# A change to a kernel

A Trainium2 kernel in Tile for eight cores. Each change is traced through the code before it is run; then its result is given, and at the end why.

## The inputs

From the reference program:

~~~python
D_MODEL = 1024
BATCH = 1
SEQ = 1024
DEPTH = 1
GRID_W = 64
CTX_LEN = 256
D_MIX = D_MODEL
D_CONV = D_MIX // 2
CONV_HEADS = 8
CONV_HEAD_DIM = D_CONV // CONV_HEADS
D_CONV_H = (CONV_HEADS // 2) * CONV_HEAD_DIM
D_SSM = D_MIX - D_CONV
SSM_GROUP = 16
SSM_GROUPS = D_SSM // SSM_GROUP
SSM_STATE = 64
D_IN = 3 * D_CONV + D_SSM
D_FF = 2816
N_MOD = 9
EPS = 1e-6
DT_MIN = 1e-3
DT_MAX = 1e-1
kernel_name = "hymba_style_conv_s5_macaron_dit_block"
_drawn_inputs = setup_float32
def setup_float32(seed: int = 0) -> dict:
    key = jax.random.key(0)
    ks = iter(jax.random.split(key, 40))
    f32 = jnp.float32
    def nrm(shape, scale):
        return scale * jax.random.normal(next(ks), shape, f32)
    def gain(shape):
        return 1.0 + nrm(shape, 0.05)
    L = DEPTH
    G, P, H = SSM_GROUPS, SSM_STATE, SSM_GROUP
    return {
        'x': nrm((BATCH, SEQ, D_MODEL), 1.0),
        'c': nrm((BATCH, D_MODEL), 1.0),
        'ctx': nrm((BATCH, CTX_LEN, D_MODEL), 1.0),
        'c_ctx': nrm((D_MODEL,), 1.0),
        'w_ada': nrm((L, D_MODEL, N_MOD * D_MODEL), 0.5 * D_MODEL ** -0.5),
        'b_ada': nrm((L, N_MOD * D_MODEL), 0.02),
        'ffn1_g_pre': gain((L, D_MODEL)),
        'ffn1_g_post': gain((L, D_MODEL)),
        'ffn1_w_gu': nrm((L, D_MODEL, 2 * D_FF), D_MODEL ** -0.5),
        'ffn1_w_down': nrm((L, D_FF, D_MODEL), D_FF ** -0.5),
        'mix_g_pre': gain((L, D_MODEL)),
        'mix_g_post': gain((L, D_MODEL)),
        'w_in': nrm((L, D_MODEL, D_IN), D_MODEL ** -0.5),
        'conv_w': nrm((L, 3, D_CONV), 3 ** -0.5),
        'ssm_lam_re': -0.5 + nrm((L, 2, G, P), 0.01),
        'ssm_lam_im': math.pi * jnp.arange(P, dtype=f32) + nrm((L, 2, G, P), 0.01),
        'ssm_log_dt': jax.random.uniform(next(ks), (L, 2, G), f32, math.log(DT_MIN), math.log(DT_MAX)),
        'ssm_b_re': nrm((L, 2, G, P, H), H ** -0.5),
        'ssm_b_im': nrm((L, 2, G, P, H), H ** -0.5),
        'ssm_c_re': nrm((L, 2, G, H, P), 0.5),
        'ssm_c_im': nrm((L, 2, G, H, P), 0.5),
        'ssm_d': nrm((L, D_SSM), 0.5),
        'w_glu': nrm((L, D_SSM, D_SSM), D_SSM ** -0.5),
        'b_glu': nrm((L, D_SSM), 0.02),
        'w_out': nrm((L, D_MIX, D_MODEL), D_MIX ** -0.5),
        'ffn2_g_pre': gain((L, D_MODEL)),
        'ffn2_g_post': gain((L, D_MODEL)),
        'ffn2_w_gu': nrm((L, D_MODEL, 2 * D_FF), D_MODEL ** -0.5),
        'ffn2_w_down': nrm((L, D_FF, D_MODEL), D_FF ** -0.5),
    }
def setup_float32(seed=0):
    import zlib
    import numpy as np
    out = dict(_drawn_inputs(seed))
    spreads = {}
    factors = {'ctx': 173.64,
     'c_ctx': 41.032,
     'ffn1_g_pre': 4.784,
     'ffn1_g_post': 6.721,
     'mix_g_post': 3.53,
     'ssm_lam_re': 200.0,
     'b_glu': 55.137,
     'ffn2_g_pre': 5.712,
     'ffn2_g_post': 7.574,
     'w_glu': 2.683,
     'ssm_lam_im': 3.648,
     'ssm_log_dt': 4.189,
     'ssm_b_re': 4.015,
     'ssm_b_im': 3.853,
     'ssm_c_re': 4.018,
     'ssm_c_im': 4.025}
    for name, (base, spread) in spreads.items():
        noise = np.random.default_rng([zlib.crc32(name.encode()), seed]).standard_normal(out[name].shape)
        drawn = base * np.exp(spread * noise) if base else spread * noise
        out[name] = jnp.asarray(drawn.astype(out[name].dtype))
    for name, factor in factors.items():
        out[name] = (out[name] * factor).astype(out[name].dtype)
    return out
def setup_inputs():
    return {k: jnp.asarray(v).astype(jnp.bfloat16) for k, v in setup_float32(0).items()}
~~~

## The kernel

This version passes the check below. Parts that the changes do not touch are left out, as marked.

~~~python
import math
import concourse.bass as bass
from concourse import mybir
from concourse.replica_groups import get_hbm_peer
BF = mybir.dt.bfloat16
F32 = mybir.dt.float32
I32 = mybir.dt.int32
AF = mybir.ActivationFunctionType
ALU = mybir.AluOpType
POOL = mybir.EngineType.Pool
P = 128
GROUPS = [list(range(8))]
EPS = 1e-6
# ... lines 14 to 16 left out
NX, NC = 128, 32
NT = NX + NC
# ... lines 19 to 36 left out
class Kernel:
    def __init__(self, tc, ins, outs, pool, psum):
        self.tc, self.nc, self.ins, self.out = tc, tc.nc, ins, outs[0]
        self.pool, self.psum = pool, psum
        self.flip = 0
    def sb(self, shape, dtype, name, tag=None, bufs=1):
        if tag is None:
            return self.pool.tile(shape, dtype, name=name)
        return self.pool.tile(shape, dtype, name=name, tag=tag, bufs=bufs)
    def ps(self, shape, dtype, tag):
        return self.psum.tile(shape, dtype, name="ps_" + tag, tag=tag)
    def exchange(self, out, src, kind, pattern):
        with self.tc.collective(replica_groups=GROUPS, shared_outs=[out], sems=1) as cc:
            inc = cc.remote_dma_broadcast_einops(out, src, remote_sem=cc.sems[0], **{kind: pattern})
            cc.wait_inc(cc.sems[0], inc, acquire=[out])
    def to_peer(self, pairs, stream):
        tc = self.tc
        with tc.collective(replica_groups=GROUPS, shared_outs=[o for o, _ in pairs], sems=len(pairs), stream=stream) as cc:
            for arm in tc.SwitchCoreId([POOL], n=128):
                peer = get_hbm_peer(arm.pa)
                for (o, src), sem in zip(pairs, cc.sems):
                    cc.remote_dma(o, src, remote_sem=sem, pid=peer.peer_pid, routing_id=peer.peer_routing_id, dma_engine_mask=peer.peer_dma_mask)
            for (o, _), sem in zip(pairs, cc.sems):
                cc.wait_inc(sem, 16, acquire=[o])
    def rsqrt(self, v, shape, name, out=None):
        nc = self.nc
        y = self.sb(shape, F32, name + "_y")[:]
        t = self.sb(shape, F32, name + "_t")[:]
        nc.vector.tensor_scalar(out=y.bitcast(I32), in0=v.bitcast(I32), scalar1=1, scalar2=None, op0=ALU.arith_shift_right)
        nc.vector.tensor_scalar(out=y.bitcast(I32), in0=y.bitcast(I32), scalar1=-1.0, scalar2=float(0x5F3759DF), op0=ALU.mult, op1=ALU.add)
        for _ in range(2):
            nc.vector.scalar_tensor_tensor(out=t, in0=y, scalar=-0.5, in1=y, op0=ALU.mult, op1=ALU.mult)
            nc.vector.tensor_tensor(out=t, in0=t, in1=v, op=ALU.mult)
            nc.vector.scalar_tensor_tensor(out=y, in0=t, scalar=1.5, in1=y, op0=ALU.add, op1=ALU.mult)
        return y
    def evac(self, out, in_):
        self.flip ^= 1
        if self.flip:
            self.nc.scalar.copy(out=out, in_=in_)
        else:
            self.nc.vector.tensor_copy(out=out, in_=in_)
    def rms_scale(self, out, sums):
        t = self.sb([P, NT], F32, "rms", "rms", 2)[:, 0 : out.shape[-1]]
        self.nc.scalar.activation(out=t, in_=sums, func=AF.Sqrt, scale=1.0 / 1024.0, bias=self.eps[:])
        with self.nc.allow_low_precision(reason="the scale multiplies bf16 activations"):
            self.nc.vector.reciprocal(out=out, in_=t)
# ... lines 83 to 96 stand in the diff
    def load_down(self, name, after=None):
        src = self.ins[name][0].rearrange("(f p) c -> p f c", p=P)
        tiles = []
        for i, (a, b) in enumerate(((0, 6), (6, 11))):
            w = self.sb([P, b - a, 1024], BF, name + str(i), "wd%d" % i)
            if i == 0:
                self.hold(w[0:1, 0, 0:1], after)
# ... lines 104 to 115 stand in the diff
            pg = self.ps([P, m], F32, "g")
            for k in range(8):
                nc.tensor.matmul(pg[:], lhsT=w[:, k, 0, cs], rhs=rhs(k, j), start=k == 0, stop=k == 7)
            pu = self.ps([P, m], F32, "u")
            for k in range(8):
                nc.tensor.matmul(pu[:], lhsT=w[:, k, 1, cs], rhs=rhs(k, j), start=k == 0, stop=k == 7)
# ... lines 122 to 127 stand in the diff
        py = self.ps([P, 2, cols.stop - cols.start], F32, "y")
        for i in range(2):
            d = 2 * j + i
            for f in range(11):
                w = wd[0][:, f] if f < 6 else wd[1][:, f - 6]
                self.nc.tensor.matmul(py[:, i, :], lhsT=w[:, d * 128 : (d + 1) * 128], rhs=act[:, f, cols], start=f == 0, stop=f == 10)
        return py
    def down(self, act, cols, wd, half):
        py = self.ps([P, 512], F32, "y")
        for f in range(11):
            w = wd[0][:, f] if f < 6 else wd[1][:, f - 6]
            self.nc.tensor.matmul(py[:], lhsT=act[:, f, cols], rhs=w[:, half * 512 : half * 512 + 512], start=f == 0, stop=f == 10)
        return py
    def add_normed(self, y, gp, x, name, next_norm):
        nc, sb = self.nc, self.sb
        V = nc.vector
        ss = sb([P, 4], F32, name + "_ss")
# ... lines 145 to 148 left out
        for i in range(2):
            sqj = sb([P, 512], BF, name + "_sq", "A", 4)
            nc.scalar.activation(out=sqj[:], in_=ys[1 - i], func=AF.Square, accum_out=ss[:, 1 - i : 2 - i])
            V.tensor_tensor(out=z[:, i], in0=ys[i], in1=gp[:, 512 * i : 512 * i + 512], op=ALU.mult)
        V.tensor_tensor(out=ss[:, 0:1], in0=ss[:, 0:1], in1=ss[:, 1:2], op=ALU.add)
        self.rms_scale(r[:, 0:1], ss[:, 0:1])
        for i in range(2):
            V.scalar_tensor_tensor(out=o[:, i], in0=z[:, i], scalar=r[:, 0:1], in1=x[:, 512 * i : 512 * i + 512], op0=ALU.mult, op1=ALU.add)
            if next_norm:
                sqj = sb([P, 512], BF, name + "_sq", "A", 4)
                nc.scalar.activation(out=sqj[:], in_=o[:, i], func=AF.Square, accum_out=ss[:, 2 + i : 3 + i])
        if not next_norm:
            return o
        V.tensor_tensor(out=ss[:, 2:3], in0=ss[:, 2:3], in1=ss[:, 3:4], op=ALU.add)
        self.rms_scale(r[:, 1:2], ss[:, 2:3])
        return o, r[:, 1:2]
    def spread(self, col, name, tag):
        bc = self.sb([P, 8, P], BF, name, tag)
        self.nc.gpsimd.tensor_copy(out=bc[:], in_=col.unsqueeze(2).to_broadcast([P, 8, P]))
        return bc
    def row_of(self, bc, ident, name):
        nc = self.nc
        o = self.sb([P, 1024], BF, name)
        for half in range(2):
            ps = self.ps([P, 4, P], F32, "u")
            for k in range(4):
                nc.tensor.matmul(ps[:, k, :], lhsT=bc[:, 4 * half + k, :], rhs=ident, start=True, stop=True)
# ... lines 176 to 182 stand in the diff
        tc, nc, ins, sb = self.tc, self.nc, self.ins, self.sb
        V = nc.vector
        pid = nc.sync.partition_id()
        hf = pid & 1
        gpid = nc.gpsimd.partition_id()
# ... lines 188 to 194 stand in the diff
        self.eps = sb([P, 1], F32, "eps")
        V.memset(self.eps[:], EPS)
        warm = sb([P, 1], F32, "warm")
        nc.scalar.activation(out=warm[:], in_=self.ones[:, 0:1], func=AF.Silu)
        vec = sb([P, P], BF, "vec")
        dtr = sb([4, 2], BF, "dtr")
        wada = sb([P, 9216], BF, "wada", "wada")[:].rearrange("p (g k c) -> p g k c", k=8, g=3)
        wa = ins["w_ada"][0].rearrange("(k p) c -> p k c", p=P)
# ... lines 203 to 208 stand in the diff
        nc.sync.dma_start(out=xp[:], in_=ins["x"][0, bass.ds(hf * -128 + 128, 128), :])
        nc.sync.dma_start(out=cc[0:32, :], in_=ins["ctx"][0, bass.ds(hf * 32, 32), :])
        nc.sync.dma_start(out=cc[32:64, :], in_=ins["ctx"][0, bass.ds(hf * -32 + 32, 32), :])
        nc.sync.dma_start(out=wada[:, 0], in_=wa[:, :, bass.ds(pid * 384, 384)])
# ... lines 213 to 221 stand in the diff
        V.memset(hor[:, 0:256], 1.0)
        V.memset(hor[:, 256:512], 0.0)
# ... lines 224 to 230 stand in the diff
            for i, r in enumerate(("re", "im")):
# ... lines 232 to 247 stand in the diff
                for k in range(8):
                    nc.tensor.matmul(pa[:, i, :], lhsT=wada[:, g, k, i * 128 : (i + 1) * 128], rhs=cs[:, k, :], start=k == 0, stop=k == 7)
            ma = sb([P, 6], F32, "ma%d" % g)
            V.tensor_copy(out=ma[:], in_=pa[:].rearrange("p i w -> p (i w)"))
            mr = sb([P, 8, 6], F32, "mr%d" % g)
            self.exchange(mr[:], ma[:], "repeat", "R p f -> S p R f")
            return mr
        def finish_ada(g, mr):
            md[g] = sb([P, 24, 2], F32, "md%d" % g)
            V.tensor_tensor(out=md[g][:], in0=mr[:].rearrange("p r (i w) -> p (r i) w", w=2), in1=vT[:, g * 24 : g * 24 + 24].unsqueeze(2).to_broadcast([P, 24, 2]), op=ALU.add)
        def pre_mods(g, w):
            gs = sb([P, 8], F32, "gs%d%d" % (g, w))
            V.scalar_tensor_tensor(out=gs[:], in0=md[g][:, 8:16, w], scalar=1.0, in1=gcols[2 * g], op0=ALU.add, op1=ALU.mult)
            sh = sb([P, 8], F32, "sh%d%d" % (g, w))
            V.tensor_copy(out=sh[:], in_=md[g][:, 0:8, w])
            return gs, sh
        def post_mods(g, w, scale):
# ... lines 265 to 327 stand in the diff
        gs1c, sh1c = pre_mods(1, 1)
        gp1x = post_mods(1, 0, 1.0)
        gs2x, sh2x = pre_mods(2, 0)
        gp2x = post_mods(2, 0, 0.5)
        GP, GS, SH = (sb([P, 8, NT], BF, n) for n in ("GP", "GS", "SH"))
        for t, vx, vc in ((GP, gp0x, gp0c), (GS, gs1x, gs1c), (SH, sh1x, sh1c)):
            nc.gpsimd.tensor_copy(out=t[:, :, NC:NT], in_=vx[:].unsqueeze(2).to_broadcast([P, 8, NX]))
            nc.gpsimd.tensor_copy(out=t[:, :, 0:NC], in_=vc[:].unsqueeze(2).to_broadcast([P, 8, NC]))
        bcs = self.spread(gp1x[:], "gp1bc", "row_bc"), self.spread(gp2x[:], "gp2bc", "xo")
        wi = ins["w_in"][0].rearrange("(k p) c -> p k c", p=P)
        win = [None] * 4
        wglu = None
        def load_win(sec, slot, after=None):
            w = sb([P, 6144 if slot else 4096], BF, "win%d" % sec, "gu%d" % slot)
            self.hold(w[0:1, 0:1], after)
# ... lines 343 to 347 left out
        rc1 = sb([P, 8, NT], BF, "rc1", "rc")
        self.to_peer([(rc1[:], snd1[:])], "f1")
        w = load_win(0, 3, rc1[0:1, 0, 0:1])
        wglu = w[:, 4096:6144].rearrange("p (k c) -> p k c", k=4)
        nc.sync.dma_start(out=wglu, in_=ins["w_glu"][0].rearrange("(k p) c -> p k c", p=P))
        wout = sb([P, 8, 1024], BF, "wout", "wada")
        self.hold(wout[0:1, 0, 0:1], rc1[0:1, 0, 0:1])
        nc.sync.dma_start(out=wout[:], in_=ins["w_out"][0].rearrange("(k p) c -> p k c", p=P))
        with tc.manual_schedule(engines={mybir.EngineType.PE, mybir.EngineType.DVE, mybir.EngineType.Activation}):
            y1 = sb([P, 8, NT], BF, "y1", "y")
            z = sb([P, 8, NT], BF, "z", "r_z")
            x1 = xT
            h = sb([P, 8, NT], BF, "h")
            sq = sb([P, 8, NT], BF, "sq", "n_pr")
            tot = self.ps([P, NT], F32, "m")
            def add_sums(tot, ks):
                for i in ks:
                    nc.tensor.matmul(tot[:], lhsT=self.ones[:], rhs=sq[:, i, :], start=i == 0, stop=i == 7)
            for j in range(4):
                k = slice(2 * j, 2 * j + 2)
                py = self.down_t(act, slice(0, NT), wd1, j)
                V.tensor_tensor(out=y1[:, k, :], in0=rc1[:, k, :], in1=py[:], op=ALU.add)
                nc.scalar.activation(out=sq[:, k, :], in_=y1[:, k, :], func=AF.Square)
# ... lines 371 to 435 left out
            for b in range(2):
                sl = slice(64 * b, 64 * b + 64)
# ... lines 438 to 446 left out
            for half in range(2):
                pt = self.ps([P, 4, P], BF, "m")
# ... lines 449 to 470 left out
            for th in range(2):
                pt = self.ps([64, 4, 128], F32, "u")
# ... lines 473 to 483 left out
            for b in range(2):
                sl = slice(64 * b, 64 * b + 64)
# ... lines 486 to 496 left out
            for m in range(4):
                pz = self.ps([P, P], F32, ("g", "u")[m % 2])
                for k in range(4):
                    nc.tensor.matmul(pz[:], lhsT=wglu[:, k, m * 128 : (m + 1) * 128], rhs=mixr[:, 4 + k, :], start=k == 0, stop=k == 3)
                nc.scalar.activation(out=sg[:, m, :], in_=pz[:], func=AF.Tanh, bias=bgl[:, m : m + 1])
                V.scalar_tensor_tensor(out=mixv[:, 4 + m], in0=sg[:, m], scalar=1.0, in1=mixr[:, 4 + m], op0=ALU.add, op1=ALU.mult)
            self.preload(AF.Sqrt, sg[0:1, 3, 0:1])
            for k in range(4, 8):
                w_out(k)
            self.keep_warm(wout[:, 0, 0:512], 20)
            x2, rx2 = self.add_normed(lambda i: po[i][:], gp1row, x1t, "m2", True)
            self.preload(AF.Silu, rx2[0:1])
            H2 = sb([P, 2, 8, NX], BF, "H2", "XT")
            x2f = x2[:].rearrange("p i d -> p (i d)")
            diag = sb([P, P], BF, "diag")
            V.tensor_scalar(out=diag[:], in0=ident[:], scalar1=rx2, scalar2=None, op0=ALU.mult)
            pts = []
            for half in range(2):
                pt = self.ps([P, 4, P], F32, "m")
                for k in range(4):
                    kk = 4 * half + k
                    nc.tensor.matmul(pt[:, k, :], lhsT=x2f[:, kk * 128 : (kk + 1) * 128], rhs=diag[:], start=True, stop=True)
                pts.append(pt)
            for k in range(4):
                nc.scalar.activation(out=H2[:, 0, k + 4, :], in_=pts[1][:, k, :], func=AF.Identity, scale=gs2x[:, k + 4 : k + 5], bias=sh2x[:, k + 4 : k + 5])
                V.tensor_scalar(out=H2[:, 0, k, :], in0=pts[0][:, k, :], scalar1=gs2x[:, k : k + 1], scalar2=sh2x[:, k : k + 1], op0=ALU.mult, op1=ALU.add)
        self.to_peer([(H2[:, 1], H2[:, 0])], "gather")
        wgu2.append(self.load_gu("ffn2_w_gu", hf, 3, H2[0:1, 1, 0, 0:1]))
        wd2 = self.load_down("ffn2_w_down", H2[0:1, 1, 0, 0:1])
        with tc.manual_schedule(engines={mybir.EngineType.PE}):
            act = self.gate_up(lambda k, j: H2[:, :, k, :] if j is None else H2[:, j, k, :], NX, wgu2)
        snd2 = sb([P, 1024], BF, "snd2", "own")
        for half in range(2):
            py = self.down(act, slice(NX, 2 * NX), wd2, half)
            self.evac(snd2[:, 512 * half : 512 * half + 512], py[:])
# ... lines 532 to 534 left out
        def y_half(i):
            py = self.down(act, slice(0, NX), wd2, i)
            V.tensor_tensor(out=y2[:, i], in0=rc2[:, 512 * i : 512 * i + 512], in1=py[:], op=ALU.add)
            return y2[:, i]
        x3 = self.add_normed(y_half, gp2row, x2[:].rearrange("p i d -> p (i d)"), "m3", False)
        for i in range(2):
# ... lines 541 to 546 stand in the diff
        def tt(o, a, b, op):
            V.tensor_tensor(out=o, in0=a, in1=b, op=op)
        def ts(o, a, s1, s2, o0, o1):
            V.tensor_scalar(out=o, in0=a, scalar1=s1, scalar2=s2, op0=o0, op1=o1) if s2 is not None else V.tensor_scalar(out=o, in0=a, scalar1=s1, scalar2=None, op0=o0)
        self.selB = sb([64, 4, 240], BF, "selB")
        nc.gpsimd.memset(self.selB[:], 0.0)
        nc.gpsimd.tensor_copy(out=self.selB[:, :, 112:128], in_=ident[0:64, 0:64].rearrange("p (g h) -> p g h", g=4))
        self.selT = sb([P, 8, 112], BF, "selT")
        nc.gpsimd.memset(self.selT[:], 0.0)
        nc.gpsimd.tensor_scalar(out=self.selT[:, :, 48:64], in0=ident[:].rearrange("p (t h) -> p t h", t=8), scalar1=0.5, scalar2=None, op0=ALU.mult)
        dg = self.dg = sb([64, 5, 64], BF, "dg")
        cw = sb([64, 5], F32, "cw")
        mh = s2T[0:64, 23:24]
        V.tensor_copy(out=cw[:, 0:1], in_=s2T[0:64, 21:22])
        V.tensor_scalar(out=cw[:, 1:3], in0=s2T[0:64, 20:23:2], scalar1=mh, scalar2=None, op0=ALU.mult)
# ... lines 562 to 574 stand in the diff
            if add:
                ts(dst, src, add, None, ALU.add, None)
            elif dst is not src:
                V.tensor_copy(out=dst, in_=src)
            ts(t[:], dst, MAGIC, None, ALU.add, None)
            ts(t[:], t[:], MAGIC, None, ALU.subtract, None)
            tt(dst, dst, t[:], ALU.subtract)
        self.nfr = 0
        ph = s4("ph")
# ... lines 584 to 606 stand in the diff
        V.tensor_copy(out=p8[:], in_=fs[:, :, 10])
        s160 = lambda n: sb([P, 4, 160], F32, "t_" + n, *(("A", 4) if n in ("np", "f1", "f2") else ()))
        np_, f1, f2 = s160("np"), s160("f1"), s160("f2")
        tt(np_[:], p8[:].unsqueeze(2).to_broadcast([P, 4, 160]), nv[:].unsqueeze(1).to_broadcast([P, 4, 160]), ALU.mult)
        self.sinT, self.cosT, self.nsinT = (sb([P, 4, 160], BF, "t_" + n) for n in ("sin", "cos", "nsin"))
# ... lines 612 to 617 stand in the diff
        nc.scalar.activation(out=sn[:], in_=fs[:], func=AF.Sin, scale=SIN_SCALE)
        nc.scalar.activation(out=cs[:], in_=fc[:], func=AF.Sin, scale=SIN_SCALE)
        nc.scalar.activation(out=sh2[:], in_=phs[:], func=AF.Sin, scale=SIN_SCALE / 2.0)
        nc.scalar.activation(out=self.sinT[:], in_=f1[:], func=AF.Sin, scale=SIN_SCALE)
        nc.scalar.activation(out=self.cosT[:], in_=f2[:], func=AF.Sin, scale=SIN_SCALE)
        nc.scalar.activation(out=self.nsinT[:], in_=f1[:], func=AF.Sin, scale=-SIN_SCALE)
        self.rho = sb([P, 4, 160], F32, "rho")
        nc.gpsimd.tensor_copy(out=self.rho[:], in_=mag[:, :, 10:11].to_broadcast([P, 4, 160]))
        nc.gpsimd.memset(self.rho[:, :, 0:1], 0.0)
# ... lines 627 to 632 stand in the diff
        V.scalar_tensor_tensor(out=t1[:], in0=sh2[:], scalar=-2.0, in1=sh2[:], op0=ALU.mult, op1=ALU.mult)
        tt(re1[:], t0[:], t1[:], ALU.add)
        V.tensor_copy(out=im1[:], in_=Li[:, :, 9])
        den = s4("den")
        tt(t0[:], lr, lr, ALU.mult)
        tt(t1[:], li, li, ALU.mult)
        tt(den[:], t0[:], t1[:], ALU.add)
        V.reciprocal(out=den[:], in_=den[:])
        cr, ci = s4("cr"), s4("ci")
        tt(t0[:], re1[:], lr, ALU.mult)
        tt(t1[:], im1[:], li, ALU.mult)
        tt(cr[:], t0[:], t1[:], ALU.add)
        tt(cr[:], cr[:], den[:], ALU.mult)
        tt(t0[:], im1[:], lr, ALU.mult)
        tt(t1[:], re1[:], li, ALU.mult)
        tt(ci[:], t0[:], t1[:], ALU.subtract)
        tt(ci[:], ci[:], den[:], ALU.mult)
        b16 = lambda x: x.unsqueeze(2).to_broadcast([P, 4, 16])
        s16 = lambda n: sb([P, 4, 16], F32, "b_" + n)
        Br, Bi, u0, u1 = s16("Br"), s16("Bi"), s16("u0"), s16("u1")
        tt(u0[:], braw[0][:], b16(cr[:]), ALU.mult)
        tt(u1[:], braw[1][:], b16(ci[:]), ALU.mult)
        tt(Br[:], u0[:], u1[:], ALU.subtract)
        tt(u0[:], braw[1][:], b16(cr[:]), ALU.mult)
        tt(u1[:], braw[0][:], b16(ci[:]), ALU.mult)
        tt(Bi[:], u0[:], u1[:], ALU.add)
        C = []
        for i in range(2):
            pt = self.ps([P, 64], BF, "m")
            nc.tensor.transpose(pt[:], craw[i][:].rearrange("q d p -> q (d p)"), ident[0:64, 0:64])
            c = sb([P, 4, 16], F32, "C%d" % i)
            V.tensor_copy(out=c[:].rearrange("p g h -> p (g h)"), in_=pt[:])
            C.append(c)
        def products(lre, lim, x, y, nm):
            bl = lambda t: t.unsqueeze(3).to_broadcast([P, 4, 9, 16])
            bx = lambda t: t[:].unsqueeze(2).to_broadcast([P, 4, 9, 16])
            q = [sb([P, 4, 9, 16], F32, "cm_%s%d" % (nm, i), "A", 4) for i in range(4)]
# ... lines 670 to 681 stand in the diff
                for g in range(4):
# ... lines 683 to 688 stand in the diff
            nc.gpsimd.memset(w[:], 0.0)
        fl = lambda t: t.rearrange("p g n h -> p g (n h)")
        for r, o in ((F, 8), (B, 0)):
# ... lines 692 to 701 stand in the diff
        for gg in range(2):
            g = 2 * half + gg
            for s in range(8):
                for i, (z, w) in enumerate(((Zr, self.W[0]), (Zi, self.W[1]))):
                    self.nc.tensor.matmul(pm[:, gg, :], lhsT=z[:, g, 112 - 16 * s : 240 - 16 * s], rhs=w[:, g, 8 - s : 16 - s, :].rearrange("p t h -> p (t h)"), start=s == 0 and i == 0, stop=s == 7 and i == 1)
        return pm
    def chunk_matrix(self, pm, ident, s2T, half):
        if half == 0:
            self.M = self.sb([P, 4, P], BF, "Mx")
        for gg in range(2):
            g = 2 * half + gg
            self.nc.vector.scalar_tensor_tensor(out=self.M[:, g, :], in0=ident[:], scalar=s2T[:, 24 + g : 25 + g], in1=pm[:, gg, :], op0=ALU.mult, op1=ALU.add)
    def state_inputs(self, Uf, j):
        nc, sb = self.nc, self.sb
        v = []
        for i, tag in enumerate(("g", "u")):
            p = self.ps([P, 2, 160], F32, tag)
            for gg in range(2):
                g = 2 * j + gg
                nc.tensor.matmul(p[0:64, gg, :], lhsT=self.BL[i][:, g, 0:64], rhs=Uf[:, g, :], start=True, stop=True)
                for c in (slice(0, 32), slice(32, 160)):
                    nc.tensor.matmul(p[64:128, gg, c], lhsT=self.BL[i][:, g, 64:128], rhs=Uf[:, g, c][:, ::-1], start=True, stop=True)
            o = sb([P, 2, 160], BF, "v%d%d" % (i, j))
            nc.scalar.copy(out=o[:], in_=p[:])
            v.append(o)
        return v
    def rotate(self, v, j, i, E):
        gs = slice(2 * j, 2 * j + 2)
        ta, tb = (self.sb([P, 2, 160], BF, "rot%d%d%s" % (i, j, n), "rot", 8) for n in "ab")
        E.tensor_tensor(out=ta[:], in0=v[i][:], in1=self.cosT[:, gs], op=ALU.mult)
        E.tensor_tensor(out=tb[:], in0=v[1 - i][:], in1=(self.nsinT if i else self.sinT)[:, gs], op=ALU.mult)
        E.tensor_tensor(out=ta[:], in0=ta[:], in1=tb[:], op=ALU.add)
        return ta
    def scan(self, t, j, i):
        g = self.sb([P, 2, 160], BF, "gs%d%d" % (i, j))
        fl = lambda x: x.rearrange("p g n -> p (g n)")
        self.nc.vector.tensor_tensor_scan(out=fl(g[:]), data0=fl(self.rho[:, 2 * j : 2 * j + 2]), data1=fl(t[:]), initial=0.0, op0=ALU.mult, op1=ALU.add)
        return g
    def unrotate(self, gs, j, E):
        p = self.sb([P, 4, 2, 128], BF, "prd%d" % j, ("n_pr", "r_z")[j])
        gr, gi = (g[:, :, 31:159] for g in gs)
        co, si, ns = (t[:, 2 * j : 2 * j + 2, 31:159] for t in (self.cosT, self.sinT, self.nsinT))
        for i, (a, b) in enumerate(((gr, co), (gi, ns), (gr, si), (gi, co))):
            E.tensor_tensor(out=p[:, i], in0=a, in1=b, op=ALU.mult)
        return p
    def readout(self, Uf, st, yg, j):
        nc = self.nc
        py = self.ps([P, 2, 128], F32, "y")
# ... lines 750 to 758 left out
    with tc.tile_pool(name="sb", bufs=1) as pool, tc.tile_pool(name="ps", bufs=2, space=bass.MemoryType.PSUM) as psum:
        with tc.manual_schedule(engines={mybir.EngineType.SP}):
            Kernel(tc, ins, outs, pool, psum).build()
~~~

## The check

Each version is built for the chip and then run in the instruction-level simulator with its race detector on. The run must end, and the outputs must be finite and agree with the reference within bounds. A version can fail by a data race, a semaphore race, a deadlock, NaN or inf, wrong values, a read of memory that it has not written, or a refusal by the build. The simulator fills memory that was never written with NaN and refuses most reads of bytes that still belong to an earlier tile. Tile gives a tile its slot at its first write; tiles of one tag take their slots in the order in which the code first writes them, while other ready work may be reordered; a deadlock over slots is found when the kernel is built. The race detector takes semaphore waits and drains, with what follows from them, as order. Queue order serves between TensorE's matmuls and transposes, except in the row-tile case below; on another engine it does not order a compute instruction's write after an earlier compute instruction's read, whatever the distance. It also counts as data races, when nothing orders them, two engines on one PSUM bank and 32-partition quadrant, reads included; two matmuls from different row tiles of one tiling mode into one bank and quadrant; and two Pool instructions in which different Q7 cores both read or both write the same 16 partitions, the cores being counted from each operand's start partition. A wait on an engine's compute instruction covers its earlier compute instructions. Most reads of SBUF or PSUM bytes last written under another tensor's name are refused, padding included.

## Change 1, to the kernel above

~~~diff
--- before.py
+++ after.py
@@ -83,14 +83,14 @@
     def preload(self, func, after):
         t = self.sb([1, 1], F32, "preload", "preload", 2)
         self.nc.scalar.activation(out=t[:], in_=after, func=func, scale=0.0, bias=self.eps[0:1, :])
-    def hold(self, tile_elem, after):
+    def hold(self, tile_elem, after, engine=None):
         if after is not None:
-            self.nc.gpsimd.tensor_copy(out=tile_elem, in_=after)
-    def load_gu(self, name, h, i, after=None):
+            (engine or self.nc.gpsimd).tensor_copy(out=tile_elem, in_=after)
+    def load_gu(self, name, h, i, after=None, engine=None):
         src = self.ins[name][0].rearrange("(k p) c -> p k c", p=P)
         a, b = FG[i]
         w = self.sb([P, 8, 2, 128 * (b - a)], BF, name + str(i), "gu%d" % i)
-        self.hold(w[0:1, 0, 0, 0:1], after)
+        self.hold(w[0:1, 0, 0, 0:1], after, engine)
         for j in range(2):
             self.nc.sync.dma_start(out=w[:, :, j, :], in_=src[:, :, bass.ds(h * 1408 + (j * 2816 + a * 128), 128 * (b - a))])
         return w
@@ -104,12 +104,12 @@
             self.nc.sync.dma_start(out=w[:], in_=src[:, a:b, :])
             tiles.append(w)
         return tiles
-    def gate_up(self, rhs, n, wgu):
+    def gate_up(self, rhs, n, wgu, then=None):
         nc = self.nc
         act = self.sb([P, 11, 2 * NT], BF, "ffn_act", "ffn_act")
         work = [(i, f, j) for j in (0, 1) for i in (0,) for f in range(*FG[0])]
         work += [(i, f, None) for i in (1, 2, 3) for f in range(*FG[i])]
-        for i, f, j in work:
+        for step, (i, f, j) in enumerate(work):
             w, a = wgu[i], FG[i][0]
             cs = slice((f - a) * 128, (f - a) * 128 + 128)
             m, o = (2 * n, 0) if j is None else (n, j * n)
@@ -122,6 +122,8 @@
             sg = self.sb([P, 2 * NT], BF, "ffn_sg", "ffn_sg", 2)
             nc.scalar.activation(out=sg[:, 0:m], in_=pg[:], func=AF.Silu)
             nc.vector.tensor_tensor(out=act[:, f, o : o + m], in0=sg[:, 0:m], in1=pu[:], op=ALU.mult)
+            for fn in (then or {}).get(step, ()):
+                fn()
         self.preload(AF.Sqrt, act[0:1, 10, 0:1])
         return act
     def down_t(self, act, cols, wd, j):
@@ -176,7 +178,7 @@
             nc.scalar.copy(out=o[:, 512 * half : 512 * half + 512], in_=ps[:].rearrange("p k d -> p (k d)"))
         return o
     def keep_warm(self, rhs, n):
-        p = self.ps([P, 512], F32, "g")
+        p = self.ps([P, rhs.shape[-1]], F32, "g")
         for i in range(n):
             self.nc.tensor.matmul(p[:], lhsT=self.ones[:], rhs=rhs, start=True, stop=True)
     def build(self):
@@ -188,7 +190,7 @@
         ident = sb([P, P], BF, "ident")
         nc.gpsimd.memset(ident[:], 0.0)
         nc.gpsimd.affine_select(out=ident[:], in_=ident[:], pattern=[[-1, P]], base=0, channel_multiplier=1, compare_op=ALU.not_equal, fill=1.0)
-        st2 = sb([64, P], BF, "st2")
+        st2 = sb([32, P], BF, "st2")
         V.memset(st2[:], 0.0)
         self.ones = sb([P, P], BF, "ones")
         V.memset(self.ones[:], 1.0)
@@ -203,6 +205,9 @@
         a, q = nc.scalar, nc.gpsimd
         a.dma_start(out=st2[0:8, :], in_=ins["c"][0, :].rearrange("(k p) -> k p", p=P))
         a.dma_start(out=st2[8:16, :], in_=ins["c_ctx"][:].rearrange("(k p) -> k p", p=P))
+        a.dma_start(out=dtr[:], in_=ins["ssm_log_dt"][0].rearrange("d g -> g d"))
+        a.dma_start(out=vec[120:124, :], in_=ins["ssm_lam_re"][0].rearrange("d g p -> g d p"))
+        a.dma_start(out=vec[124:128, :], in_=ins["ssm_lam_im"][0].rearrange("d g p -> g d p"))
         xo, xp = sb([P, 1024], BF, "xo", "xo"), sb([P, 1024], BF, "xp", "own")
         cc = sb([64, 1024], BF, "cc", "y")
         nc.sync.dma_start(out=xo[:], in_=ins["x"][0, bass.ds(hf * 128, 128), :])
@@ -213,9 +218,7 @@
         q.dma_start(out=vec[0:72, :], in_=ins["b_ada"][0, :].rearrange("(k p) -> k p", p=P))
         gains = ["ffn1_g_pre", "ffn1_g_post", "mix_g_pre", "mix_g_post", "ffn2_g_pre", "ffn2_g_post"]
         for i, nm in enumerate(gains):
-            (nc.sync if i < 2 else q).dma_start(out=vec[72 + 8 * i : 80 + 8 * i, :], in_=ins[nm][0, :].rearrange("(k p) -> k p", p=P))
-        q.dma_start(out=vec[120:124, :], in_=ins["ssm_lam_re"][0].rearrange("d g p -> g d p"))
-        q.dma_start(out=vec[124:128, :], in_=ins["ssm_lam_im"][0].rearrange("d g p -> g d p"))
+            (nc.sync if i < 4 else q).dma_start(out=vec[72 + 8 * i : 80 + 8 * i, :], in_=ins[nm][0, :].rearrange("(k p) -> k p", p=P))
         wgu1 = [self.load_gu("ffn1_w_gu", hf, 0)]
         nc.sync.dma_start(out=st2[16:20, :], in_=ins["b_glu"][0, :].rearrange("(k p) -> k p", p=P))
         hor = sb([1, 512], BF, "hor", "A", 4)
@@ -224,7 +227,6 @@
         nc.sync.dma_start(out=st2[20:23, 0:64], in_=ins["conv_w"][0, :, bass.ds(pid * 64, 64)])
         nc.sync.dma_start(out=st2[23:24, 0:64], in_=hor[:, bass.ds(pid * 64, 64)])
         nc.sync.dma_start(out=st2[24:28, :], in_=ins["ssm_d"][0, :].rearrange("(g h) -> g h", h=16).unsqueeze(1).to_broadcast([4, 8, 16]))
-        nc.sync.dma_start(out=dtr[:], in_=ins["ssm_log_dt"][0].rearrange("d g -> g d"))
         braw = [sb([P, 4, 16], BF, "braw%d" % i) for i in range(2)]
         craw = [sb([64, 2, 64], BF, "craw%d" % i) for i in range(2)]
         def load_rest(md0):
@@ -232,16 +234,11 @@
                 for d in range(2):
                     nc.sync.dma_start(out=braw[i][64 * d : 64 * d + 64, :, :], in_=ins["ssm_b_" + r][0, d].rearrange("g p h -> p g h"))
                 nc.sync.dma_start(out=craw[i][:], in_=ins["ssm_c_" + r][0].rearrange("d g h p -> (g h) d p"))
-            wgu1.append(self.load_gu("ffn1_w_gu", hf, 1, md0))
+            wgu1.append(self.load_gu("ffn1_w_gu", hf, 1, md0, V))
+            wgu1.extend(self.load_gu("ffn1_w_gu", hf, i) for i in (2, 3))
             for g in (1, 2):
                 nc.sync.dma_start(out=wada[:, g], in_=wa[:, :, bass.ds(pid * 384 + g * 3072, 384)])
-            wgu1.extend(self.load_gu("ffn1_w_gu", hf, i) for i in (2, 3))
             return self.load_down("ffn1_w_down")
-        pt = self.ps([P, 64], BF, "m")
-        nc.tensor.transpose(pt[:, 0:16], st2[0:16, :], ident[0:16, 0:16])
-        cs = sb([P, 8, 2], BF, "cs")
-        nc.scalar.activation(out=cs[:], in_=pt[:, 0:16].rearrange("p (w k) -> p k w", w=2), func=AF.Silu)
-        md = [None] * 3
         def ada(g):
             pa = self.ps([P, 3, 2], F32, "m")
             for i in range(3):
@@ -265,63 +262,88 @@
             gp = sb([P, 8], F32, "gp%d%d" % (g, w))
             V.scalar_tensor_tensor(out=gp[:], in0=md[g][:, 16:24, w], scalar=scale, in1=gcols[2 * g + 1], op0=ALU.mult, op1=ALU.mult)
             return gp
-        vT = sb([P, P], F32, "vT")
-        gcols = [vT[:, 72 + 8 * i : 80 + 8 * i] for i in range(6)]
-        mr0 = ada(0)
-        ss = sb([P, 3], F32, "ss")
-        V.memset(ss[:], 1.0)
-        rows = [(xo, 128), (xp, 128), (cc, 64)]
-        for i, (t, n) in enumerate(rows):
-            sqj = sb([P, 1024], BF, "sqj", "A", 4)
-            nc.scalar.activation(out=sqj[0:n, :], in_=t[0:n, :], func=AF.Square, accum_out=ss[0:n, i : i + 1])
-        V.tensor_scalar(out=ss[:], in0=ss[:], scalar1=1.0 / 1024.0, scalar2=EPS, op0=ALU.mult, op1=ALU.add)
-        rr = self.rsqrt(ss[:], [P, 3], "rr")
-        XT = sb([P, 8, 2, NT], BF, "XT", "XT")
-        def transpose8(src, n, sink):
-            for half in range(2):
-                pt = self.ps([P, 4, P], BF, "m")
-                for k in range(4):
-                    kk = half * 4 + k
-                    nc.tensor.transpose(pt[:, k, 0:n], src[0:n, kk * 128 : (kk + 1) * 128], ident[0:n, 0:n])
-                sink(slice(half * 4, half * 4 + 4), pt)
-        for i, (t, n) in enumerate(rows):
-            xn = sb([P, 1024], BF, "xn", "A", 4)
-            V.tensor_scalar(out=xn[0:n, :], in0=t[0:n, :], scalar1=rr[0:n, i : i + 1], scalar2=None, op0=ALU.mult)
-            if i < 2:
-                transpose8(xn, n, lambda k, p, i=i: self.evac(XT[:, k, i, NC:NT], p[:]))
-            else:
-                transpose8(xn, n, lambda k, p: self.evac(XT[:, k, :, 0:NC], p[:, :, 0:64].rearrange("p k (j t) -> p k j t", j=2)))
-        pv = self.ps([P, P], BF, "m")
-        nc.tensor.transpose(pv[:], vec[:], ident[:])
-        V.tensor_copy(out=vT[:], in_=pv[:])
-        finish_ada(0, mr0)
-        gs0x, sh0x = pre_mods(0, 0)
-        gs0c, sh0c = pre_mods(0, 1)
-        for k in range(8):
-            for sl, gs, sh in ((slice(NC, NT), gs0x, sh0x), (slice(0, NC), gs0c, sh0c)):
-                if k in (3, 6):
-                    nc.scalar.activation(out=XT[:, k, :, sl], in_=XT[:, k, :, sl], func=AF.Identity, scale=gs[:, k : k + 1], bias=sh[:, k : k + 1])
+        with tc.manual_schedule(engines={mybir.EngineType.PE}):
+            self.keep_warm(self.ones[:], 32)
+            pt = self.ps([P, 16], BF, "g")
+            nc.tensor.transpose(pt[:], st2[0:16, :], ident[0:16, 0:16])
+            cs = sb([P, 8, 2], BF, "cs")
+            md = [None] * 3
+            st3 = sb([4, P], BF, "st3")
+            V.tensor_copy(out=st3[:].rearrange("g (d p) -> g d p", d=2), in_=dtr[:].unsqueeze(2).to_broadcast([4, 2, 64]))
+            pdt = self.ps([P, 4], BF, "u")
+            nc.tensor.transpose(pdt[:], st3[:], ident[0:4, 0:4])
+            ss = sb([P, 3], F32, "ss")
+            rows = [(xo, 128), (xp, 128), (cc, 64)]
+            for i, (t, n) in enumerate(rows):
+                sqj = sb([P, 1024], BF, "sqj", "A", 4)
+                if i == 1:
+                    V.scalar_tensor_tensor(out=sqj[0:n, :], in0=t[0:n, :], scalar=1.0, in1=t[0:n, :], op0=ALU.mult, op1=ALU.mult, accum_out=ss[0:n, i : i + 1])
                 else:
-                    V.tensor_scalar(out=XT[:, k, :, sl], in0=XT[:, k, :, sl], scalar1=gs[:, k : k + 1], scalar2=sh[:, k : k + 1], op0=ALU.mult, op1=ALU.add)
-        gp0x, gp0c = post_mods(0, 0, 0.5), post_mods(0, 1, 0.5)
-        wd1 = load_rest(md[0][0:1, 0, 0:1])
-        V.tensor_copy(out=st2[32:33, 0:1], in_=XT[0:1, 7, 0, 0:1])
-        V.tensor_copy(out=st2[32:36, :].rearrange("g (d p) -> g d p", d=2), in_=dtr[:].unsqueeze(2).to_broadcast([4, 2, 64]))
-        pt = self.ps([P, 64], BF, "m")
-        nc.tensor.transpose(pt[:, 0:36], st2[0:36, :], ident[0:36, 0:36])
-        s2T = sb([P, 36], F32, "s2T")
-        V.tensor_copy(out=s2T[:], in_=pt[:, 0:36])
-        mr1, mr2 = ada(1), ada(2)
-        xT = sb([P, 8, NT], BF, "xT")
-        transpose8(xo, 128, lambda k, p: self.evac(xT[:, k, NC:NT], p[:]))
-        transpose8(cc, 32, lambda k, p: self.evac(xT[:, k, 0:NC], p[:, :, 0:32]))
-        self.ssm_params(ident, vT, s2T, braw, craw)
-        selB, selT = self.selB, self.selT
-        act = self.gate_up(lambda k, j: XT[:, k].rearrange("p j t -> p (j t)") if j is None else XT[:, k, j], NT, wgu1)
-        snd1 = sb([P, 8, NT], BF, "snd1", "own")
-        for j in range(4):
-            py = self.down_t(act, slice(NT, 2 * NT), wd1, j)
-            self.evac(snd1[:, 2 * j : 2 * j + 2, :], py[:])
+                    nc.scalar.activation(out=sqj[0:n, :], in_=t[0:n, :], func=AF.Square, accum_out=ss[0:n, i : i + 1])
+                if i == 0:
+                    nc.scalar.activation(out=cs[:], in_=pt[:].rearrange("p (w k) -> p k w", w=2), func=AF.Silu)
+            vT = sb([P, P], F32, "vT")
+            gcols = [vT[:, 72 + 8 * i : 80 + 8 * i] for i in range(6)]
+            pv = self.ps([P, P], BF, "y")
+            nc.tensor.transpose(pv[:], vec[:], ident[:])
+            V.tensor_copy(out=vT[:], in_=pv[:])
+            V.tensor_scalar(out=ss[:], in0=ss[:], scalar1=1.0 / 1024.0, scalar2=EPS, op0=ALU.mult, op1=ALU.add)
+            rr = self.rsqrt(ss[:], [P, 3], "rr")
+            mr0 = ada(0)
+            self.ssm_decay(vT, pdt)
+            XT = sb([P, 8, 2, NT], BF, "XT", "XT")
+            def transpose8(src, n, sink):
+                for half in range(2):
+                    pt = self.ps([P, 4, P], BF, "m")
+                    for k in range(4):
+                        kk = half * 4 + k
+                        nc.tensor.transpose(pt[:, k, 0:n], src[0:n, kk * 128 : (kk + 1) * 128], ident[0:n, 0:n])
+                    sink(slice(half * 4, half * 4 + 4), pt)
+            for i, (t, n) in enumerate(rows):
+                xn = sb([P, 1024], BF, "xn", "A", 4)
+                V.tensor_scalar(out=xn[0:n, :], in0=t[0:n, :], scalar1=rr[0:n, i : i + 1], scalar2=None, op0=ALU.mult)
+                if i < 2:
+                    transpose8(xn, n, lambda k, p, i=i: self.evac(XT[:, k, i, NC:NT], p[:]))
+                else:
+                    transpose8(xn, n, lambda k, p: self.evac(XT[:, k, :, 0:NC], p[:, :, 0:64].rearrange("p k (j t) -> p k j t", j=2)))
+            self.keep_warm(self.ones[:], 8)
+            wd1 = load_rest(mr0[0:1, 0, 0:1])
+            finish_ada(0, mr0)
+            gs0x, sh0x = pre_mods(0, 0)
+            gs0c, sh0c = pre_mods(0, 1)
+            for k in range(8):
+                for sl, gs, sh in ((slice(NC, NT), gs0x, sh0x), (slice(0, NC), gs0c, sh0c)):
+                    if k in (3, 6):
+                        nc.scalar.activation(out=XT[:, k, :, sl], in_=XT[:, k, :, sl], func=AF.Identity, scale=gs[:, k : k + 1], bias=sh[:, k : k + 1])
+                    else:
+                        V.tensor_scalar(out=XT[:, k, :, sl], in0=XT[:, k, :, sl], scalar1=gs[:, k : k + 1], scalar2=sh[:, k : k + 1], op0=ALU.mult, op1=ALU.add)
+            s2T = sb([P, 28], F32, "s2T")
+            xT = sb([P, 8, NT], BF, "xT")
+            gp0, late = [], []
+            def small_vectors():
+                pt = self.ps([P, 28], BF, "m")
+                nc.tensor.transpose(pt[:], st2[0:28, :], ident[0:28, 0:28])
+                V.tensor_copy(out=s2T[:], in_=pt[:])
+            params = self.ssm_params(ident, vT, s2T, braw, craw)
+            part = lambda: next(params, None)
+            then = {
+                1: [lambda: gp0.extend(post_mods(0, w, 0.5) for w in (0, 1)), small_vectors, part],
+                2: [lambda: transpose8(xo, 128, lambda k, p: self.evac(xT[:, k, NC:NT], p[:]))],
+                3: [lambda: transpose8(cc, 32, lambda k, p: self.evac(xT[:, k, 0:NC], p[:, :, 0:32])), part],
+                4: [part],
+                5: [part],
+                6: [part],
+                8: [part],
+                9: [part, lambda: late.append(ada(1))],
+                10: [part, lambda: late.append(ada(2))],
+            }
+            act = self.gate_up(lambda k, j: XT[:, k].rearrange("p j t -> p (j t)") if j is None else XT[:, k, j], NT, wgu1, then)
+            (gp0x, gp0c), (mr1, mr2) = gp0, late
+            selB, selT = self.selB, self.selT
+            snd1 = sb([P, 8, NT], BF, "snd1", "own")
+            for j in range(4):
+                py = self.down_t(act, slice(NT, 2 * NT), wd1, j)
+                self.evac(snd1[:, 2 * j : 2 * j + 2, :], py[:])
         finish_ada(1, mr1)
         finish_ada(2, mr2)
         gs1x, sh1x = pre_mods(1, 0)
@@ -541,6 +563,22 @@
             oall = sb([P, 8, 512], BF, "oall%d" % i, ("wada", "gu1")[i])
             self.exchange(oall[:], x3[:, i], "repeat", "R p f -> S p R f")
             nc.sync.dma_start(out=self.out[0, :, 512 * i : 512 * i + 512].rearrange("(r t) d -> t r d", t=128), in_=oall[:])
+    def ssm_decay(self, vT, pdt):
+        nc, sb = self.nc, self.sb
+        G = nc.gpsimd
+        dt, self.a, self.b = (sb([P, 4], F32, "p_" + n) for n in ("dt", "a", "b"))
+        kv = self.kv = sb([P, 11], F32, "kv")
+        G.iota(kv[0:64, 0:9], pattern=[[1, 9]], base=0, channel_multiplier=0, allow_small_or_imprecise_dtypes=True)
+        G.iota(kv[64:128, 0:9], pattern=[[-1, 9]], base=8, channel_multiplier=0, allow_small_or_imprecise_dtypes=True)
+        G.memset(kv[:, 9:10], 1.0)
+        G.memset(kv[:, 10:11], 8.0)
+        nc.scalar.activation(out=dt[:], in_=pdt[:], func=AF.Exp)
+        G.tensor_tensor(out=self.a[:], in0=vT[:, 120:124], in1=dt[:], op=ALU.mult)
+        ka, self.mag = (sb([P, 4, 11], F32, "q_" + n) for n in ("ka", "mag"))
+        G.tensor_tensor(out=ka[:], in0=self.a[:].unsqueeze(2).to_broadcast([P, 4, 11]), in1=kv[:].unsqueeze(1).to_broadcast([P, 4, 11]), op=ALU.mult)
+        nc.scalar.activation(out=self.mag[:], in_=ka[:], func=AF.Exp)
+        self.preload(AF.Silu, self.mag[0:1, 0, 0:1])
+        G.tensor_tensor(out=self.b[:], in0=vT[:, 124:128], in1=dt[:], op=ALU.mult)
     def ssm_params(self, ident, vT, s2T, braw, craw):
         nc, sb = self.nc, self.sb
         V = nc.vector
@@ -562,13 +600,9 @@
         V.tensor_tensor(out=cw[:, 3:5], in0=s2T[0:64, 20:23:2], in1=cw[:, 1:3], op=ALU.subtract)
         for i in range(5):
             V.tensor_scalar(out=dg[:, i, :], in0=ident[0:64, 0:64], scalar1=cw[:, i : i + 1], scalar2=None, op0=ALU.mult)
-        lr, li, ldt = vT[:, 120:124], vT[:, 124:128], s2T[:, 32:36]
+        lr, li = vT[:, 120:124], vT[:, 124:128]
         s4 = lambda n: sb([P, 4], F32, "p_" + n)
-        dt = s4("dt")
-        nc.scalar.activation(out=dt[:], in_=ldt, func=AF.Exp)
-        a, b = s4("a"), s4("b")
-        tt(a[:], lr, dt[:], ALU.mult)
-        tt(b[:], li, dt[:], ALU.mult)
+        a, b, mag = self.a, self.b, self.mag
         def frac(dst, src, add, scratch=None):
             t = scratch if scratch is not None else sb(list(dst.shape), F32, "fr%d" % self.nfr, "fr%d" % dst.shape[-1], 1)
             self.nfr += 1
@@ -584,23 +618,16 @@
         ts(ph[:], b[:], 1.0 / TWO_PI, None, ALU.mult, None)
         phs = s4("phs")
         frac(phs[:], ph[:], 0)
-        kv = sb([P, 11], F32, "kv")
-        nc.gpsimd.iota(kv[0:64, 0:9], pattern=[[1, 9]], base=0, channel_multiplier=0, allow_small_or_imprecise_dtypes=True)
-        nc.gpsimd.iota(kv[64:128, 0:9], pattern=[[-1, 9]], base=8, channel_multiplier=0, allow_small_or_imprecise_dtypes=True)
-        nc.gpsimd.memset(kv[:, 9:10], 1.0)
-        nc.gpsimd.memset(kv[:, 10:11], 8.0)
         b49 = lambda x: x.unsqueeze(2).to_broadcast([P, 4, 11])
-        k49 = kv[:].unsqueeze(1).to_broadcast([P, 4, 11])
+        k49 = self.kv[:].unsqueeze(1).to_broadcast([P, 4, 11])
         s9 = lambda n: sb([P, 4, 11], F32, "q_" + n)
-        ka, kp = s9("ka"), s9("kp")
-        tt(ka[:], b49(a[:]), k49, ALU.mult)
+        kp = s9("kp")
         tt(kp[:], b49(phs[:]), k49, ALU.mult)
-        mag = s9("mag")
-        nc.scalar.activation(out=mag[:], in_=ka[:], func=AF.Exp)
         fs, fc = s9("fs"), s9("fc")
         frac(fs[:], kp[:], 0)
         frac(fc[:], kp[:], 0.25)
         sn, cs = s9("sn"), s9("cs")
+        yield
         nv = sb([P, 160], F32, "nv")
         nc.gpsimd.iota(nv[:], pattern=[[1, 160]], base=0, channel_multiplier=0, allow_small_or_imprecise_dtypes=True)
         p8 = s4("p8")
@@ -612,6 +639,7 @@
         f0 = sb([P, 4, 160], F32, "t_f0", "A", 4)
         frac(f1[:], np_[:], 0, f0)
         frac(f2[:], np_[:], 0.25, f0)
+        yield
         tanh_a = s4("tha")
         sh2 = s4("sh2")
         nc.scalar.activation(out=tanh_a[:], in_=a[:], func=AF.Tanh, scale=0.5)
@@ -627,6 +655,7 @@
         Lr, Li = s9("Lr"), s9("Li")
         tt(Lr[:], mag[:], cs[:], ALU.mult)
         tt(Li[:], mag[:], sn[:], ALU.mult)
+        yield
         re1, im1, t0, t1 = s4("re1"), s4("im1"), s4("t0"), s4("t1")
         V.scalar_tensor_tensor(out=t0[:], in0=mag[:, :, 9], scalar=1.0, in1=tanh_a[:], op0=ALU.add, op1=ALU.mult)
         tt(t0[:], t0[:], cs[:, :, 9], ALU.mult)
@@ -670,12 +699,21 @@
             for o, l, v in ((q[0], lre, x), (q[1], lim, y), (q[2], lim, x), (q[3], lre, y)):
                 V.tensor_tensor(out=o[:], in0=bl(l), in1=bx(v), op=ALU.mult)
             return q
+        yield
         F, B = slice(0, 64), slice(64, 128)
         q = products(Lr[:, :, 0:9][:, :, ::-1], Li[:, :, 0:9][:, :, ::-1], Br, Bi, "b")
-        self.BL = []
+        bls = []
         for i in range(2):
             bl = sb([P, 4, 9, 16], BF, "BQ%d" % i)
             V.tensor_tensor(out=bl[:], in0=q[2 * i][:], in1=q[2 * i + 1][:], op=ALU.add if i else ALU.subtract)
+            bls.append(bl)
+        self.Z = sb([P, 4, 240], BF, "Zr"), sb([P, 4, 240], BF, "Zi")
+        for z, src in zip(self.Z, (Br, Bi)):
+            nc.gpsimd.memset(z[:], 0.0)
+            nc.gpsimd.tensor_copy(out=z[:, :, 112:128], in_=src[:])
+        yield
+        self.BL = []
+        for i, bl in enumerate(bls):
             pt = self.ps([P, 2, 4, P], BF, "m")
             o = sb([P, 4, P], BF, "BLT%d" % i)
             for d in range(2):
@@ -683,6 +721,7 @@
                     nc.tensor.transpose(pt[:, d, g, :], bl[:, g, 1 - d : 9 - d].rearrange("p s h -> p (s h)"), ident[:])
                 nc.scalar.copy(out=o[:, :, 64 * d : 64 * d + 64], in_=pt[:, d, :, 64 * d : 64 * d + 64])
             self.BL.append(o)
+        yield
         q = products(Lr[:, :, 0:9], Li[:, :, 0:9], C[0], C[1], "c")
         W = [sb([P, 4, 17, 16], BF, "W%d" % i) for i in range(2)]
         for w in W:
@@ -692,10 +731,7 @@
             V.tensor_tensor(out=W[0][r, :, o : o + 9], in0=q[0][r], in1=q[1][r], op=ALU.subtract)
             V.scalar_tensor_tensor(out=fl(W[1][r, :, o : o + 9]), in0=fl(q[2][r]), scalar=-1.0, in1=fl(q[3][r]), op0=ALU.mult, op1=ALU.subtract)
         self.W = W
-        self.Z = sb([P, 4, 240], BF, "Zr"), sb([P, 4, 240], BF, "Zi")
-        for z, src in zip(self.Z, (Br, Bi)):
-            nc.gpsimd.memset(z[:], 0.0)
-            nc.gpsimd.tensor_copy(out=z[:, :, 112:128], in_=src[:])
+        yield
     def within_chunk(self, half):
         Zr, Zi = self.Z
         pm = self.ps([P, 2, P], F32, "g")
~~~

### Trace

1. The diff in order:
- `hold` and `load_gu` take an `engine`.
- `gate_up` takes `then`, a map from step to callbacks.
- `keep_warm` sizes its PSUM tile from `rhs` (tag "g").
- `st2` shrinks from 64 to 32 partitions.
- The `dtr` and lambda loads move to the scalar queue, and two more gains move to sync.
- `gu1` is held by DVE on `mr0`, and `gu2`/`gu3` load before `wada` groups 1 and 2.
- The block from the first transpose to `snd1` is rewritten under a manual PE schedule. It uses PSUM tags g, u, y and m, the new tile `st3`, a smaller `s2T`, and a `ss` without its memset.
- `ssm_decay` is new: `kv`, `a`, `b`, `mag` on Pool and ScalarE.
- `ssm_params` becomes a generator with seven `yield`s, and `Z` moves earlier.

2. Does `st2` at 32 rows still hold everything? The loads fill 0:8, 8:16, 16:20, 20:23, 23:24 and 24:28. Rows 20:24 get only 64 columns, but `V.memset(st2[:], 0.0)` covers the rest. The old rows 32:36 (the dt values) move to `st3`, all four rows of which are written by `V.tensor_copy(out=st3[:]...)` from `dtr`. `s2T` has 28 columns; `chunk_matrix` reads `24 + g` for g up to 3, so 27 is the last. The row use fits.

3. Is every row of `vec` written before `nc.tensor.transpose(pv[:], vec[:], ident[:])`? b_ada gives 0:72, six gains give 72:120, and the lambdas give 120:124 and 124:128. All 128 rows have a DMA, only on other queues, and Tile tracks those as dependencies.

4. `pdt` is [128, 4] BF from a 4-row transpose with a 4x4 identity: shape legal. `dt` is an Exp of PSUM by ScalarE into SBUF. Pool then reads `vT`, `dt`, `kv` and `self.a`, all SBUF, so no Pool instruction touches PSUM. `kv` is written in 0:9 for both partition halves, and in columns 9 and 10 for all. The Pool multiply reads upper partitions which a different Q7 core may have written in the iota; the Trainium skill's GPSIMD page requires a semaphore wait there. Tile traces that read-after-write and generates the semaphores.

5. PSUM space: m, g, u and y with two buffers each make eight banks, as before. `keep_warm(self.ones[:], 32)` writes [128, 128] fp32, 512 bytes. `pt` for BL is 2*4*128*2 = 2048 bytes, exactly one bank. No new tag appears in PSUM.

6. Does the generator finish? Yields follow `sn, cs`; the two `frac` calls on f1 and f2; `Lr, Li`; the `products` definition; `Z`; `BL`; and `self.W`. That is seven. `part` stands at steps 1, 3, 4, 5, 6, 8, 9 and 10: eight calls, so the seventh, at step 9, sets `self.W`. The eighth meets the end and `next(params, None)` absorbs it. FG is left out, but eleven f values plus a repeated FG[0] give at least twelve steps, so key 10 is reached, and `late` gets two entries and `gp0` two.

7. Are reads after the reordering preceded by their writes? `small_vectors` at step 1 comes before `part` in the same list, so `s2T` is written before `cw` reads it. `post_mods(0, w, ...)` needs `md[0]`, set by `finish_ada(0, mr0)` before `gate_up`. `mag` is set by `ssm_decay`, which is called before `ssm_params`. `ada(1)` at step 9 reads `wada[:, 1]`, issued in `load_rest`. In code order each writer precedes its reader.

8. Can the orders deadlock? On SP, `gu1` waits for the DVE hold, which waits for `mr0`. `mr0` needs `ada(0)`, whose `wada[:, 0]` and `cs` inputs are issued ahead of it. On PE, `pv`, `ada(0)` and the transposes depend on loads issued before `load_rest`. Later PE work waits on `gu2`, `gu3` and `wada[:, 1:3]`, none of which waits on later PE work. Tag "A" has four slots: `hor`, three `sqj`, three `xn`, then the parameter scratch, then four `products` tiles twice. The first set of products is consumed by the `bl` operations before the second set is written. No cycle appears in the printed lines.

9. The row sums. The removed block held `V.memset(ss[:], 1.0)`. The new block has `ss = sb([P, 3], F32, "ss")` and then goes straight to the loop. Is another writer covering the whole tile? Trips:
- i = 0, n = 128: ScalarE `accum_out=ss[0:128, 0:1]`.
- i = 1, n = 128: DVE `accum_out=ss[0:128, 1:2]`.
- i = 2, n = 64: ScalarE `accum_out=ss[0:64, 2:3]`.

Nothing writes `ss[64:128, 2:3]`, 64 partitions of 4 bytes each.

10. Is that part read? `V.tensor_scalar(out=ss[:], in0=ss[:], scalar1=1.0 / 1024.0, scalar2=EPS, ...)` reads all [128, 3], hence the 64 unwritten words. The tile has its own name and no shared tag, so no earlier tile's values stand in. The simulator holds NaN there. `self.rsqrt(ss[:], [P, 3], "rr")` then carries it on. The user is `rr[0:n, i : i + 1]` with n = 64 for column 2, so the bad lanes never reach `xn` or the output. The final numbers would be unharmed, yet the read itself happens on every schedule.

11. Remaining: `scalar_tensor_tensor` with `accum_out` for i = 1 takes two SBUF inputs from the same tile, both starting at partition 0, and writes its own column. `hold` by DVE converts fp32 to BF at one element, and the load then overwrites it in order. `snd1` reuses `xp` under "own" after `xp`'s readers, and `y1` reuses `cc`'s slot after the step-3 transposes. None of these outranks step 10.

12. The certain fault is the read of `ss[64:128, 2:3]`, never written since the memset went. It is met early, before the first feed-forward, and needs no particular timing. NaN would also turn up in the scratch lanes, but the unwritten read comes first. The forecast is a failure by reading unwritten memory.

Verdict before the run: it reads memory that it has not written, or goes out of bounds (chance of passing: 6 in 100).

### Result

The version read memory that it had not written, or went out of bounds.

~~~text
concourse.bass_interp.WorkerFailure: Worker process crashed during simulation: 1 (exit code 1), 2 (exit code 1), 3 (exit code 1), 4 (exit code 1), 6 (exit code 1), 7 (exit code 1), 8 (exit code 1)
Worker 1 raised RuntimeError: Attempt to read data for sbuf tensor ss_198 (id: 25) accessed memory that's partially uninitialized
(The other workers' errors are in this exception's `raised`, and on stderr.)
~~~

## Trying a fix

Steps 9 and 10 found this fault: the message's tensor `ss_198` is the tile `ss` of [128, 3], and its "partially uninitialized" part is `ss[64:128, 2:3]`, read whole by the scaling `V.tensor_scalar`. The repair has to write those 64 words before the partial sums land, as the removed memset did.

~~~diff
--- before.py
+++ after.py
@@ -274,4 +274,5 @@
             nc.tensor.transpose(pdt[:], st3[:], ident[0:4, 0:4])
             ss = sb([P, 3], F32, "ss")
+            V.memset(ss[:], 1.0)
             rows = [(xo, 128), (xp, 128), (cc, 64)]
             for i, (t, n) in enumerate(rows):
~~~

The memset writes all 128 x 3 words of `ss` before any `accum_out`, so the scaling and `rsqrt` read only written memory. It adds no tile and no PSUM use; Tile orders the ScalarE sums after it. What weighs against a pass is everything behind the early stop: Pool's new work in `ssm_decay` and the PE order were never reached by this run. Chance of passing: 80 in 100.

The patched version passed the check.

The pass confirms that the missing writer of `ss` was what stopped the kernel; the patched version was not run on a chip. The patch cures the unwritten read. It gives up only the memset's removal and puts the ScalarE sums after a DVE write. Setting only `ss[64:128, 2:3]` would also serve, at any point before the scaling reads `ss`: no partial sum lands in those words. The order "before the partial sums land" is needed only for a memset that covers the words of the sums. The forecast's "never reached by this run" goes too far: Pool's `kv` writes in `ssm_decay` and PE's first `keep_warm` do not wait for `ss`.

## Why change 1 failed

The deciding rule, that a `V.tensor_scalar` may not read bytes never written, comes from the check and the message. Before the change, the memset ahead of the loop covered the lanes that the 64-row `cc` leaves out.

On a chip the code confines the damage: DVE works lane by lane, and `rr[0:n, i : i + 1]` uses column 2 only for n = 64, so the stale lanes reach no output. Only the checker objects (not run on a chip).

The trace in hindsight. The forecast of the failure was right, and steps 9 and 10 decided it. Step 6's "at least twelve steps" rests on the left-out FG; its eleven f values come from the 11-block `act`. The patched version's pass also settles, for the simulator, the doubts about deadlock, `accum_out` on DVE and the moved loads.

To carry over. When a rewrite drops a memset, list which partitions and columns the remaining writers cover, and compare that with the widest later read of the tile, even if the extra lanes are never used.
